# Gated linear attention block with adaptive normalization, output projection and residual

A Trainium2 kernel in Tile, and a series of changes to it. Each change is traced through the code, then its result is given.

The kernel normalizes and modulates `x`, then projects it to q, k and a decay gate, with most operands split into high and low `float32r` parts that are multiplied as the three products of `PAIRS`. A main sequence of 48 steps follows: steps 0 to 31 compute v and the output gate for head `s // 8` and token tile `s % 8`, and steps 32 to 47 compute the output projection, the residual and the final normalization. After each of the eight `kt` groups of matmuls in a step, `run_hooks` runs the functions that `hooks(s)` listed for that position, so the attention pipeline runs `LAG` steps behind the projection. Both pools have `bufs=1`, so each tag is one slot that passes on when its last access is done, and reads and writes of one tile are ordered as the code lists them.

## The inputs

The reference program's inputs, by name, type and shape:

~~~text
x: float32 [1, 1024, 1024]
c: float32 [1, 1024]
ada_w: float32 [1, 1024, 3072]
ada_b: float32 [1, 3072]
norm_g: float32 [1, 1024]
gla_w_in: float32 [1, 1024, 3088]
gla_w_alpha: float32 [1, 16, 512]
gla_b_alpha: float32 [1, 512]
gla_norm_g: float32 [1, 256]
gla_w_out: float32 [1, 1024, 1024]
dsw_w_in: float32 [0, 1024, 10240]
dsw_w_out: float32 [0, 1024, 1024]
rel_bias: float32 [32, 16]
final_g: float32 [1024]
~~~

## The kernel

This version passes the check below.

~~~python
import math
import concourse.bass as bass
import concourse.tile as tile
from concourse import mybir
from concourse._compat import with_exitstack
F32 = mybir.dt.float32
F32R = mybir.dt.float32r
U8 = mybir.dt.uint8
AF = mybir.ActivationFunctionType
ALU = mybir.AluOpType
D = 1024
NT = 8
NH = 4
EPS = 1e-6
QS = 128 ** -0.5
LAG = 4
LNEXP = "natural_log_exp_and_others"
@with_exitstack
def gla_block(ctx, tc, x, c, ada_w, ada_b, norm_g, w_in, w_alpha, b_alpha, gn_g, w_out, final_g, out):
    nc = tc.nc
    pe, act, dve, pool, sync = nc.tensor, nc.scalar, nc.vector, nc.gpsimd, nc.sync
    sb = ctx.enter_context(tc.tile_pool(name="sb", bufs=1))
    ps = ctx.enter_context(tc.tile_pool(name="ps", bufs=1, space=bass.MemoryType.PSUM))
    ctx.enter_context(tc.manual_schedule())
    cnt = [0]
    def T(tag, shape, dt=F32):
        cnt[0] += 1
        return sb.tile(shape, dt, name=f"{tag}_{cnt[0]}", tag=tag)
    def P(tag, shape=(128, 512)):
        cnt[0] += 1
        return ps.tile(list(shape), F32, name=f"p{tag}_{cnt[0]}", tag="p" + tag)
    def f(ap):
        return ap.bitcast(F32)
    x, ada_w, ada_b, w_in, w_out = x[0], ada_w[0], ada_b[0], w_in[0], w_out[0]
    xt = x.rearrange("(t p) d -> t p d", p=128)
    ot = out[0].rearrange("(t p) d -> t p d", p=128)
    ada4 = ada_w.rearrange("(k p) (s c) -> p k s c", p=128, s=3)
    wink = w_in.rearrange("(k p) c -> k p c", p=128)
    winp = w_in.rearrange("(k p) c -> p k c", p=128)
    woutk = w_out.rearrange("(k p) c -> k p c", p=128)
    rows = T("rows", [38, 128])
    sync.dma_start(rows[0:8, :], c[0].rearrange("(a b) -> a b", b=128))
    act.dma_start(rows[8:16, :], norm_g[0].rearrange("(a b) -> a b", b=128))
    act.dma_start(rows[16:32, :], ada_b[0:2048].rearrange("(a b) -> a b", b=128))
    act.dma_start(rows[32:34, :], gn_g[0].rearrange("(a b) -> a b", b=128))
    act.dma_start(rows[34:38, :], b_alpha[0].rearrange("(a b) -> a b", b=128))
    XS, ADA, WRAW = {}, {}, {}
    def load_x(t):
        XS[t] = T(f"x{t % 4}", [128, D])
        sync.dma_start(XS[t], xt[t])
    def load_ada(kt, j):
        a = T(f"qk{j + 2 * (kt % 2)}1", [128, 4, 2, 128])
        ADA[kt, j] = a
        for s in range(2):
            sync.dma_start(a[:, :, s, :], ada4[:, 4 * j:4 * j + 4, s, kt * 128:(kt + 1) * 128])
    def load_w(kt):
        for i in range(2):
            WRAW[kt, i] = T(f"raw{2 * (kt % 2) + i}", [128, 512])
            sync.dma_start(WRAW[kt, i], wink[kt, :, 512 * i:512 * i + 512])
    for t in range(4):
        load_x(t)
    load_ada(0, 0)
    load_ada(0, 1)
    load_w(0)
    ident = T("ident", [128, 128])
    pool.memset(ident, 1.0)
    pool.affine_select(ident, ident, pattern=[[1, 128]], base=0, channel_multiplier=-1,
                       compare_op=ALU.is_equal, fill=0.0)
    ones = T("ones", [128, 128])
    dve.memset(ones, 1.0)
    mh = T("mh", [128, 4])
    dve.memset(mh, -0.5)
    ptr = P("tr")
    pe.transpose(ptr[:, 0:38], rows, ident[:38, :38])
    cols = T("cols", [128, 38])
    dve.tensor_copy(cols, ptr[:, 0:38])
    cact = T("cact", [128, 8])
    act.activation(cact, cols[:, 0:8], AF.Silu)
    act.preload_act_table_set(LNEXP)
    bsc1 = T("bsc1", [128, 8])
    dve.tensor_scalar(bsc1, cols[:, 24:32], 1.0, None, op0=ALU.add)
    gcol = cols[:, 32:34]
    bcol = cols[:, 34:38]
    scol = T("scol", [128, 8])
    tcol = T("tcol", [128, 8])
    ss = T("ss", [128, 8])
    rst = T("rst", [128, 8])
    def rms_x(t):
        jk = T("hl7" if t < 4 else "G", [128, D])
        u = ss[:, t:t + 1]
        act.activation(jk, XS[t], AF.Square, accum_out=u)
        dve.tensor_scalar(u, u, 1.0 / D, EPS, op0=ALU.mult, op1=ALU.add)
        pool.tensor_tensor(rst[:, t:t + 1], u, mh[:, 0:1], op=ALU.pow)
        dve.tensor_scalar(XS[t], XS[t], rst[:, t:t + 1], None, op0=ALU.mult)
    ACC = {}
    def mod_acc(kt, j):
        if j == 0:
            ACC[kt] = [T(f"{n}{kt % 2}", [128, 256]) for n in ("Sf", "AT")]
        for kk in range(4 * j, 4 * j + 4):
            a = ADA[kt, j][:, kk % 4].rearrange("p s c -> p (s c)")
            acc = ACC[kt][kk % 2]
            if kk < 2:
                dve.tensor_scalar(acc, a, cact[:, kk:kk + 1], None, op0=ALU.mult)
            else:
                dve.scalar_tensor_tensor(acc, a, cact[:, kk:kk + 1], acc, op0=ALU.mult, op1=ALU.add)
        if j == 1:
            dve.tensor_tensor(ACC[kt][0], ACC[kt][0], ACC[kt][1], op=ALU.add)
    def mod_mm(kt):
        pm = P("md")
        acc = ACC[kt][0]
        pe.matmul(pm[:, 0:1], acc[:, 0:128], ones[:, 0:1], start=True, stop=True)
        pe.matmul(pm[:, 1:2], acc[:, 128:256], ones[:, 0:1], start=True, stop=True)
        dve.tensor_tensor(tcol[:, kt:kt + 1], pm[:, 0:1], cols[:, 16 + kt:17 + kt], op=ALU.add)
        dve.scalar_tensor_tensor(scol[:, kt:kt + 1], pm[:, 1:2], bsc1[:, kt:kt + 1],
                                 cols[:, 8 + kt:9 + kt], op0=ALU.add, op1=ALU.mult)
    HH, HL = {}, {}
    HP = {}
    def h_tr(kt, half, bank):
        p = HP[kt, half] = P(bank)
        for i in range(4):
            pe.transpose(p[:, i * 128:(i + 1) * 128], XS[4 * half + i][:, kt * 128:(kt + 1) * 128], ident)
    def h_hi(kt, half):
        if half == 0:
            HH[kt] = T(f"hh{kt}", [128, D], F32R)
            HL[kt] = T(f"hl{kt}", [128, D], F32R)
        t = HP[kt, half, "t"] = T(f"Shl{kt % 2}", [128, 512])
        act.activation(t, HP[kt, half], AF.Identity, scale=scol[:, kt:kt + 1], bias=tcol[:, kt:kt + 1])
        act.activation(HH[kt][:, 512 * half:512 * half + 512], t, AF.Copy)
    def h_lo(kt, half):
        hs = slice(512 * half, 512 * half + 512)
        dve.tensor_tensor(HL[kt][:, hs], HP[kt, half, "t"], f(HH[kt][:, hs]), op=ALU.subtract)
    def h_tile(kt, half, bank):
        h_tr(kt, half, bank)
        h_hi(kt, half)
        h_lo(kt, half)
    WH, WL = {}, {}
    def w_split(kt):
        WH[kt] = T(f"wa{2 * kt}", [128, D], F32R)
        WL[kt] = T(f"wa{2 * kt + 1}", [128, D], F32R)
        for i in range(2):
            cs = slice(512 * i, 512 * i + 512)
            act.activation(WH[kt][:, cs], WRAW[kt, i], AF.Copy)
            pool.tensor_tensor(WL[kt][:, cs], WRAW[kt, i], f(WH[kt][:, cs]), op=ALU.subtract)
    PAIRS = ((0, 0), (0, 1), (1, 0))
    def proj_pass(p, kt, half, m, j):
        hs = slice(512 * half, 512 * half + 512)
        w = (WH, WL, WH)[j][kt]
        h = (HH, HH, HL)[j][kt]
        pe.matmul(p, w[:, m * 128:(m + 1) * 128], h[:, hs],
                  start=(kt == 0 and j == 0), stop=(kt == 7 and j == 2))
    QK = {}
    def evac_qk(p, m, half, eng):
        h, isk = m % 4, m // 4
        if (h, half) not in QK:
            QK[h, half] = T(f"qk{h}{half}", [128, 2, 512])
        dst = QK[h, half][:, isk, :]
        if eng == "a":
            act.activation(dst, p, AF.Copy, scale=1.0 if isk else QS)
        elif isk:
            dve.tensor_copy(dst, p)
        else:
            dve.tensor_scalar(dst, p, QS, None, op0=ALU.mult)
    for t in range(4):
        rms_x(t)
    mod_acc(0, 0)
    mod_acc(0, 1)
    h_tr(0, 0, "tr")
    mod_mm(0)
    load_ada(1, 0)
    load_ada(1, 1)
    load_w(1)
    h_hi(0, 0)
    mod_acc(1, 0)
    h_lo(0, 0)
    w_split(0)
    mod_acc(1, 1)
    M6 = [0, 4, 1, 5, 2, 6]
    mp = {m: P(f"m{i}") for i, m in enumerate(M6)}
    for kt in range(8):
        if kt < 6:
            load_ada(kt + 2, 0)
            load_ada(kt + 2, 1)
            load_w(kt + 2)
        for m in M6:
            proj_pass(mp[m], kt, 0, m, 0)
        if kt < 7:
            h_tr(kt + 1, 0, "tr")
            w_split(kt + 1)
        for m in M6:
            proj_pass(mp[m], kt, 0, m, 1)
        if kt < 7:
            mod_mm(kt + 1)
            h_hi(kt + 1, 0)
            if kt < 6:
                mod_acc(kt + 2, 0)
            h_lo(kt + 1, 0)
            if kt < 6:
                mod_acc(kt + 2, 1)
        for m in M6:
            proj_pass(mp[m], kt, 0, m, 2)
    for i, m in enumerate(M6):
        evac_qk(mp[m], m, 0, "ad"[i % 2])
    for t in range(4, 8):
        load_x(t)
    gw = T("ATf0", [128, 8, 16])
    act.dma_start(gw, winp[:, :, 2048:2064])
    war = T("qk30", [128, 512])
    dve.memset(war, 0.0)
    for q0 in (0, 32, 64, 96):
        act.dma_start(war[q0:q0 + 16, :], w_alpha[0])
    WG = T("wg", [128, 8, 128], F32R)
    WA = T("WA", [128, 512], F32R)
    zz = T("ATf1", [128, 128])
    pool.memset(zz, 0.0)
    dve.tensor_copy(WG, zz.rearrange("p (o m) -> p o m", o=1).to_broadcast([128, 8, 128]))
    for q0 in (0, 32, 96):
        act.activation(WG[:, :, q0:q0 + 16], gw, AF.Copy)
    dve.tensor_tensor(WG[:, :, 64:80], gw, f(WG[:, :, 0:16]), op=ALU.subtract)
    act.activation(WA, war, AF.Copy)
    dve.tensor_tensor(WA[32:64, :], war[32:64, :], f(WA[32:64, :]), op=ALU.subtract)
    G = T("G", [128, D], F32R)
    for t in range(4, 8):
        rms_x(t)
    def g_mm(half, bank):
        p = P(bank)
        hs = slice(512 * half, 512 * half + 512)
        for kt in range(8):
            pe.matmul(p, WG[:, kt, :], HH[kt][:, hs], start=kt == 0, stop=False)
            pe.matmul(p, WG[:, kt, :], HL[kt][:, hs], start=False, stop=kt == 7)
        act.activation(G[:, hs], p, AF.Copy)
        dve.tensor_tensor(G[96:128, hs], p[96:128, :], f(G[96:128, hs]), op=ALU.subtract)
    for i, m in enumerate((3, 7)):
        p = P(f"m{i}")
        for kt in range(8):
            for j in range(3):
                proj_pass(p, kt, 0, m, j)
            if kt % 2 == 1:
                k1 = 4 * i + kt // 2
                h_tile(k1, 1, ("tr", "m4")[k1 % 2])
        evac_qk(p, m, 0, "ad"[i])
    g_mm(0, "md")
    RING = ["x0", "x1", "x2", "x3", "wa0", "wa1", "wa2", "wa3"]
    WP, WPR = {}, {}
    def load_piece(b, kt, slot=None):
        if slot is None:
            r = T(f"raw{kt % 4 if kt < 6 else kt - 6}", [128, 512])
        else:
            if slot not in WPR:
                WPR[slot] = T(slot, [128, 2, 512])
            r = WPR[slot][:, kt % 2, :]
        WPR[b, kt] = r
        if b < 4:
            sync.dma_start(r[:, 0:256], wink[kt, :, 1024 + 256 * b:1280 + 256 * b])
            sync.dma_start(r[:, 256:512], wink[kt, :, 2064 + 256 * b:2320 + 256 * b])
        else:
            sync.dma_start(r, woutk[kt, :, 512 * (b - 4):512 * (b - 4) + 512])
    def scale_piece(b, kt):
        r = WPR[b, kt]
        dve.scalar_tensor_tensor(r, r, gcol[:, kt % 2:kt % 2 + 1],
                                 GB[:, 512 * (b - 4):512 * (b - 4) + 512], op0=ALU.mult, op1=ALU.mult)
    def conv_piece(b, kt):
        w = T(RING[kt], [128, 2, 512], F32R)
        WP[b, kt] = w
        r = WPR[b, kt]
        act.activation(w[:, 0, :], r, AF.Copy)
        eng = dve if kt in (0, 1, 3, 5, 7) else pool
        eng.tensor_tensor(w[:, 1, :], r, f(w[:, 0, :]), op=ALU.subtract)
    p3, p7 = P("m2"), P("m3")
    for kt in range(8):
        for j in range(3):
            proj_pass(p3, kt, 1, 3, j)
            proj_pass(p7, kt, 1, 7, j)
    evac_qk(p3, 3, 1, "a")
    evac_qk(p7, 7, 1, "d")
    for kt in range(4):
        load_piece(0, kt)
    for kt in range(4):
        conv_piece(0, kt)
        load_piece(0, kt + 4)
    g_mm(1, "md")
    mp = {m: P(b) for b, m in zip(("m0", "m1", "m4", "m5", "tr", "md"), M6)}
    for kt in range(8):
        for j in range(3):
            for m in M6:
                proj_pass(mp[m], kt, 1, m, j)
        if kt in (1, 2):
            conv_piece(0, 2 * kt + 2)
            conv_piece(0, 2 * kt + 3)
    for i, m in enumerate(M6):
        evac_qk(mp[m], m, 1, "ad"[i % 2])
    rs = T("rs", [128, 256])
    pool.memset(rs, 1.0)
    for s in range(2):
        pool.memset(rs[:, 128 * s:128 * s + 1], 0.0)
    mask = T("mask", [128, 128], U8)
    mf = T("D3", [128, 128])
    pool.memset(mf, 1.0)
    pool.affine_select(mf, mf, pattern=[[1, 128]], base=0, channel_multiplier=-1,
                       compare_op=ALU.is_ge, fill=0.0)
    dve.tensor_copy(mask, mf)
    ATF = [T(f"ATf{i}", [128, 128]) for i in range(2)]
    for i in range(2):
        pool.memset(ATF[i], 0.0)
    ET = T("wa14", [128, 4, 256])
    KT = T("wa15", [128, 2, 2, 256], F32R)
    SF = [T(f"Sf{i}", [128, 256]) for i in range(2)]
    dec = T("dec", [128, 32])
    oss = T("oss", [128, 32])
    ors = T("ors", [128, 32])
    V, OG, X, SHL, KD = {}, {}, {}, {}, {}
    def c4(ap):
        return ap.rearrange("p (c i) -> p c i", i=64)
    def e_head(u):
        h, half, o = u // 4, (u % 4) // 2, 256 * (u % 2)
        pz = P("tr")
        ts = slice(256 * (u % 4), 256 * (u % 4) + 256)
        pe.matmul(pz[:, :256], WA[:, 128 * h:128 * h + 128], G[:, ts], start=True, stop=True)
        t1, t2 = ET[:, 0, :], ET[:, 1, :]
        dve.tensor_scalar(t2, pz[:, :256], bcol[:, h:h + 1], 0.0, op0=ALU.add, op1=ALU.min)
        act.activation(t1, pz[:, :256], AF.Abs, bias=bcol[:, h:h + 1])
        act.activation(t1, t1, AF.Exp, scale=-1.0)
        act.activation(t1, t1, AF.Ln, bias=1.0)
    def e_scan(u):
        t1, t2, B, D1 = (ET[:, i, :] for i in range(4))
        dve.tensor_tensor(t2, t2, t1, op=ALU.subtract)
        dve.tensor_tensor_scan(B, rs, t2, 0.0, op0=ALU.mult, op1=ALU.add)
        B4 = c4(B)
        dve.tensor_tensor(c4(D1), B4, B4[:, :, 32:33].to_broadcast([128, 4, 64]), op=ALU.subtract)
        Xf = T("wa7", [128, 896])
        X[u] = Xf
        Q = Xf[:, 0:384].rearrange("p (s i) -> p s i", s=2)
        B2 = B.rearrange("p (s i) -> p s i", s=2)
        dve.tensor_tensor(Q[:, :, 64:128], B2[:, :, 64:128], B2[:, :, 32:33].to_broadcast([128, 2, 64]),
                          op=ALU.subtract)
        kd = T("D3", [128, 256])
        KD[u] = kd
        pool.tensor_tensor(kd.rearrange("p (s i) -> p s i", s=2),
                           B2[:, :, 127:128].to_broadcast([128, 2, 128]), B2, op=ALU.subtract)
    def e_exp(u):
        B, D1 = ET[:, 2, :], ET[:, 3, :]
        Xf, kd = X[u], KD[u]
        Q = Xf[:, 0:384].rearrange("p (s i) -> p s i", s=2)
        q4 = Xf[:, 0:384].rearrange("p (s a i) -> p s a i", s=2, a=3)
        B2 = B.rearrange("p (s i) -> p s i", s=2)
        act.activation(Xf[:, 640:896], B, AF.Exp, scale=1 / 16)
        act.activation(q4[:, :, 0:3:2, :], D1.rearrange("p (s a i) -> p s a i", s=2, a=2), AF.Exp, scale=1 / 16)
        act.activation(Q[:, :, 64:128], Q[:, :, 64:128], AF.Exp, scale=1 / 16)
        act.activation(Xf[:, 384:640], D1, AF.Exp, scale=-1 / 16)
        act.activation(kd, kd, AF.Exp, scale=1 / 16)
        act.activation(dec[:, 2 * u:2 * u + 2], B2[:, :, 127], AF.Exp, scale=1 / 16)
    def e_mul(u):
        h, half, o = u // 4, (u % 4) // 2, 256 * (u % 2)
        q = QK[h, half][:, 0, o:o + 256]
        k = QK[h, half][:, 1, o:o + 256]
        Xf, kd = X[u], KD[u]
        Q = Xf[:, 0:384].rearrange("p (s i) -> p s i", s=2)
        q2 = q.rearrange("p (s i) -> p s i", s=2)
        dve.tensor_tensor(Xf[:, 640:896], Xf[:, 640:896], q, op=ALU.mult)
        dve.tensor_tensor(Q[:, :, 0:128], Q[:, :, 0:128], q2, op=ALU.mult)
        dve.tensor_tensor(Q[:, :, 128:192], Q[:, :, 128:192], q2[:, :, 64:128], op=ALU.mult)
        dve.tensor_tensor(Xf[:, 384:640], Xf[:, 384:640], k, op=ALU.mult)
        dve.tensor_tensor(kd, kd, k, op=ALU.mult)
    def e_split(u):
        Xf = X[u]
        xh = T(f"wa{8 + u % 2}", [128, 896], F32R)
        xl = T(f"wa{10 + u % 2}", [128, 896], F32R)
        act.activation(xh, Xf, AF.Copy)
        pool.tensor_tensor(xl, Xf, f(xh), op=ALU.subtract)
        X[u] = (xh, xl)
    def e_kt(u):
        p = P("md")
        for s in range(2):
            pe.transpose(p[:, 128 * s:128 * s + 128], KD[u][:, 128 * s:128 * s + 128], ident)
        kt = KT[:, u % 2]
        act.activation(kt[:, 0, :], p[:, :256], AF.Copy)
        dve.tensor_tensor(kt[:, 1, :], p[:, :256], f(kt[:, 0, :]), op=ALU.subtract)
    def mm3(p, a, b, first=True, last=True):
        for j, (i0, i1) in enumerate(PAIRS):
            pe.matmul(p, a[i0], b[i1], start=first and j == 0, stop=last and j == 2)
    ATH, PO = {}, {}
    def gla_at(n):
        u, s = n // 2, n % 2
        p = P("m0")
        mm3(p[:, 0:192], [a[:, 384 + 128 * s:512 + 128 * s] for a in X[u]],
            [a[:, 192 * s:192 * s + 192] for a in X[u]])
        at = ATF[n % 2]
        dve.copy_predicated(at[0:64, :], mask[0:64, :], p[0:64, 0:128])
        dve.copy_predicated(at[64:128, 64:128], mask[64:128, 64:128], p[64:128, 128:192])
        a = T(f"AT{n % 2}", [128, 2, 128], F32R)
        ATH[n] = a
        dve.tensor_copy(a[:, 0, :], at)
        dve.tensor_tensor(a[:, 1, :], at, f(a[:, 0, :]), op=ALU.subtract)
    def vt(n):
        v = V[n // 2]
        return [v[:, n % 2, 0, :], v[:, n % 2, 1, :]]
    def gla_kv(n):
        if n % 8 == 7:
            return
        u, s = n // 2, n % 2
        p = P("m1")
        kt = KT[:, u % 2]
        mm3(p[:, :256], [kt[:, i, 128 * s:128 * s + 128] for i in range(2)], vt(n))
        sf, so = SF[(n + 1) % 2], SF[n % 2]
        if n % 8 == 0:
            dve.tensor_copy(sf, p[:, :256])
        else:
            dve.scalar_tensor_tensor(sf, so, dec[:, n:n + 1], p[:, :256], op0=ALU.mult, op1=ALU.add)
        sh = T(f"Shl{n % 2}", [128, 2, 256], F32R)
        SHL[n + 1] = sh
        act.activation(sh[:, 0, :], sf, AF.Copy)
        pool.tensor_tensor(sh[:, 1, :], sf, f(sh[:, 0, :]), op=ALU.subtract)
    def gla_o(n):
        u, s = n // 2, n % 2
        p = P(("m4", "m5")[n % 2])
        PO[n] = p
        a = ATH[n]
        inter = n % 8 != 0
        if inter:
            mm3(p[:, :256], [X[u][i][:, 640 + 128 * s:768 + 128 * s] for i in range(2)],
                [SHL[n][:, i, :] for i in range(2)], last=False)
        mm3(p[:, :256], [a[:, 0, :], a[:, 1, :]], vt(n), first=not inter)
        act.activation(p[:, 256:512], p[:, :256], AF.Square, accum_out=oss[:, n:n + 1])
        dve.tensor_scalar(oss[:, n:n + 1], oss[:, n:n + 1], 1.0 / 256, EPS, op0=ALU.mult, op1=ALU.add)
        pool.tensor_tensor(ors[:, n:n + 1], oss[:, n:n + 1], mh[:, 0:1], op=ALU.pow)
    def gla_og(n):
        og = OG[n // 4][:, n % 4, :]
        dve.scalar_tensor_tensor(og, PO[n][:, :256], ors[:, n:n + 1], og, op0=ALU.mult, op1=ALU.mult)
    def og_tag(b):
        return f"wa{12 + b}" if b < 2 else f"qk{b // 2 - 1}{b % 2}"
    VB = ["m2", "m3"]
    def vr_evac(n, p):
        if n % 2 == 0:
            V[n // 2] = T(f"wa{4 + n // 2 % 3}", [128, 2, 2, 256], F32R)
        if n % 4 == 0:
            OG[n // 4] = T(og_tag(n // 4), [128, 4, 256])
        v = V[n // 2][:, n % 2]
        act.activation(v[:, 0, :], p[:, 0:256], AF.Copy)
        dve.tensor_tensor(v[:, 1, :], p[:, 0:256], f(v[:, 0, :]), op=ALU.subtract)
        act.activation(OG[n // 4][:, n % 4, :], p[:, 256:512], AF.Copy)
    def silu(b):
        o = OG[b].rearrange("p a e -> p (a e)")
        act.activation(o, o, AF.Silu)
        act.preload_act_table_set(LNEXP)
    GB = T("wg", [128, D])
    GA = {}
    def gate_init():
        pool.memset(GB, 0.0)
        sync.dma_start(GB[0:1, :], ada_b[2048:3072].rearrange("(o d) -> o d", o=1))
    def gate_load(i):
        GA[i] = T(f"raw{i % 4}", [128, 512])
        kk, j = i // 2, i % 2
        sync.dma_start(GA[i], ada_w[kk * 128:(kk + 1) * 128, 2048 + 512 * j:2560 + 512 * j])
    def gate_acc(i):
        kk, j = i // 2, i % 2
        g = GB[:, 512 * j:512 * j + 512]
        dve.scalar_tensor_tensor(g, GA[i], cact[:, kk:kk + 1], g, op0=ALU.mult, op1=ALU.add)
    def gate_bc(i):
        p = P("tr")
        pe.matmul(p, ones, GB[:, 512 * i:512 * i + 512], start=True, stop=True)
        dve.tensor_copy(GB[:, 512 * i:512 * i + 512], p)
    OT = {}
    def o_tr(t):
        oh = T(f"hh{t}", [128, 8, 128], F32R)
        ol = T(f"hl{t}", [128, 8, 128], F32R)
        OT[t] = (oh, ol)
        for g in range(2):
            p = P(("tr", "md")[g])
            for i in range(4):
                e = 4 * g + i
                src = OG[(e // 2) * 2 + t // 4][:, t % 4, 128 * (e % 2):128 * (e % 2) + 128]
                pe.transpose(p[:, 128 * i:128 * i + 128], src, ident)
            hi = oh[:, 4 * g:4 * g + 4, :].rearrange("p a b -> p (a b)")
            lo = ol[:, 4 * g:4 * g + 4, :].rearrange("p a b -> p (a b)")
            act.activation(hi, p, AF.Copy)
            dve.tensor_tensor(lo, p, f(hi), op=ALU.subtract)
    XRT = ["qk30", "G", "qk31", "wa7", "wa4", "wa5", "wa6", "wa8"]
    XR = {}
    def load_xr(t):
        XR[t] = T(XRT[t], [128, D])
        sync.dma_start(XR[t], xt[t])
    def hooks(s):
        H = {}
        def at(k, fn, *a):
            H.setdefault(k, []).append((fn, a))
        n = s - LAG
        u = (s - 2) // 2
        if s % 4 == 1 and 5 <= s <= 33:
            at(4, silu, s // 4 - 1)
        if 0 <= u < 16:
            if s % 2 == 0:
                at(0, e_head, u)
                at(3, e_scan, u)
                at(4, e_exp, u)
                at(6, e_mul, u)
            else:
                at(0, e_split, u)
                at(3, e_kt, u)
        if 0 <= n < 32:
            at(1, gla_at, n)
            at(2, gla_kv, n)
            at(5, gla_o, n)
        if 0 <= n - 2 < 32:
            at(1, gla_og, n - 2)
        b, t = s // 8, s % 8
        if b < 5:
            xs = f"qk{b}0" if b < 4 else "wa10"
            if t == 5:
                for k in range(4):
                    at(5, load_piece, b + 1, k)
            if t == 6:
                at(0, load_piece, b + 1, 4, xs)
                at(0, load_piece, b + 1, 5, xs)
            if t == 7:
                for k in range(6):
                    at(k + 2, conv_piece, b + 1, k)
                at(4, load_piece, b + 1, 6)
                at(5, load_piece, b + 1, 7)
            if b >= 3:
                if t == 6:
                    for k in range(4):
                        at(4 + k, scale_piece, b + 1, k)
                if t == 7:
                    at(0, scale_piece, b + 1, 4)
                    at(1, scale_piece, b + 1, 5)
        if t == 0 and 1 <= b < 6:
            for k in (6, 7):
                if b >= 4:
                    at(k - 6, scale_piece, b, k)
                at(k - 6, conv_piece, b, k)
        if s < 5:
            for i in range(4):
                if s > 0:
                    at(i, gate_acc, 4 * (s - 1) + i)
                if s < 4:
                    at(4, gate_load, 4 * s + i)
            if s == 0:
                at(0, gate_init)
        if s == 5:
            at(2, gate_bc, 0)
            at(6, gate_bc, 1)
        if s >= 31 and s < 39:
            at(5, o_tr, s - 31)
        if s >= 32 and s < 40:
            at(4, load_xr, s - 32)
        return H
    def run_hooks(H, k):
        for fn, a in H.get(k, ()):
            fn(*a)
    for s in range(32):
        H = hooks(s)
        t = s % 8
        p = P(VB[s % 2])
        for kt in range(8):
            w = WP[s // 8, kt]
            for j, (hi, wi) in enumerate(PAIRS):
                h = (HH, HL)[hi][kt]
                pe.matmul(p, h[:, 128 * t:128 * t + 128], w[:, wi, :],
                          start=(kt == 0 and j == 0), stop=(kt == 7 and j == 2))
            run_hooks(H, kt)
        vr_evac(s, p)
    fg = None
    for s in range(32, 48):
        H = hooks(s)
        a, t = (s - 32) // 8, s % 8
        p = P(VB[s % 2])
        for kt in range(8):
            w = WP[4 + a, kt]
            mm_o = OT[t]
            for j, (oi, wi) in enumerate(PAIRS):
                pe.matmul(p, mm_o[oi][:, kt, :], w[:, wi, :],
                          start=(kt == 0 and j == 0), stop=(kt == 7 and j == 2))
            run_hooks(H, kt)
        xr = XR[t]
        cs = slice(512 * a, 512 * a + 512)
        dve.tensor_tensor(xr[:, cs], p, xr[:, cs], op=ALU.add)
        if s == 36:
            fg = T("wa9", [128, D])
            sync.dma_start(fg, bass.AP(tensor=final_g.tensor, offset=final_g.offset, ap=[[0, 128], [1, D]]))
        if a == 1:
            fss = T(f"fs{t % 2}", [128, 4])
            jk = T("wa10" if t % 2 else "wa11", [128, D])
            act.activation(jk, xr, AF.Square, accum_out=fss[:, 0:1])
            dve.tensor_scalar(fss[:, 1:2], fss[:, 0:1], 1.0 / D, EPS, op0=ALU.mult, op1=ALU.add)
            pool.tensor_tensor(fss[:, 2:3], fss[:, 1:2], mh[:, 0:1], op=ALU.pow)
            dve.scalar_tensor_tensor(xr, xr, fss[:, 2:3], fg, op0=ALU.mult, op1=ALU.mult)
            sync.dma_start(ot[t], xr)
_INS = ["x", "c", "ada_w", "ada_b", "norm_g", "gla_w_in", "gla_w_alpha", "gla_b_alpha", "gla_norm_g",
        "gla_w_out", "final_g"]
def kernel(**inputs):
    import numpy as np
    import concourse.bacc as bacc
    from concourse.bass_utils import run_bass_kernel_spmd as run
    nc = bacc.Bacc("TRN2", target_bir_lowering=False, num_devices=1)
    arrays, args = {}, []
    for n in _INS:
        a = np.ascontiguousarray(inputs[n])
        arrays["in_" + n] = a
        args.append(nc.dram_tensor("in_" + n, a.shape, mybir.dt.from_np(a.dtype), kind="ExternalInput").ap())
    o = nc.dram_tensor("out_0", (1, 1024, 1024), F32, kind="ExternalOutput").ap()
    with tile.TileContext(nc) as tc:
        gla_block(tc, *args, o)
    r = run(nc, [arrays], core_ids=[0])
    return r.results[0]["out_0"]
~~~

## The check

Each version is built for the chip and then run in the instruction-level simulator with its race detector on. The run must end, and the outputs must be finite and agree with the reference within bounds. A version can fail by a data race (a PSUM bank conflict among them), a semaphore race, a deadlock, NaN or inf, wrong values, a read of memory that it has not written, or a refusal by the build. The simulator fills memory that was never written with NaN and refuses most reads of bytes that still belong to an earlier tile. Tile gives a tile its slot at its first write; tiles of one tag take their slots in the order in which the code first writes them, while other ready work may be reordered; a deadlock over slots is found when the kernel is built.

## Change 1, to the kernel above

~~~diff
--- before.py
+++ after.py
@@ -454,10 +454,11 @@
         kk, j = i // 2, i % 2
         g = GB[:, 512 * j:512 * j + 512]
         dve.scalar_tensor_tensor(g, GA[i], cact[:, kk:kk + 1], g, op0=ALU.mult, op1=ALU.add)
-    def gate_bc(i):
-        p = P("tr")
-        pe.matmul(p, ones, GB[:, 512 * i:512 * i + 512], start=True, stop=True)
-        dve.tensor_copy(GB[:, 512 * i:512 * i + 512], p)
+    def gate_bc():
+        for i in range(2):
+            p = P("tr")
+            pe.matmul(p, ones, GB[:, 512 * i:512 * i + 512], start=True, stop=True)
+            dve.tensor_copy(GB[:, 512 * i:512 * i + 512], p)
     OT = {}
     def o_tr(t):
         oh = T(f"hh{t}", [128, 8, 128], F32R)
@@ -535,9 +536,8 @@
                     at(4, gate_load, 4 * s + i)
             if s == 0:
                 at(0, gate_init)
-        if s == 5:
-            at(2, gate_bc, 0)
-            at(6, gate_bc, 1)
+        if s == 6:
+            at(1, gate_bc)
         if s >= 31 and s < 39:
             at(5, o_tr, s - 31)
         if s >= 32 and s < 40:
~~~

The change merges the two `gate_bc` calls into one function that loops over both halves of `GB`, and runs it once in step 6 at hook 1 instead of twice in step 5. Two things are to be checked: whether the `ptr` slot passes from `e_head` through both loop rounds without a circular wait, and whether each half of `GB` holds every `gate_acc` sum before its matmul and the broadcast before `scale_piece`.

The PSUM pool has `bufs=1`, so `ptr` is a single slot. In step 6, hook 0 runs `e_head(2)`: one matmul writes `pz`, and `dve.tensor_scalar` and the `AF.Abs` activation read it. These two need that matmul, the `bcol` column written before step 0 and the `ET` slices that `e_scan(1)` read in step 4. At hook 1 the matmul of round 0 waits for these two reads, its `dve.tensor_copy` waits for that matmul, and the matmul of round 1 waits for that copy. The next holder is `e_head(3)` in step 8. Every wait points to earlier code, so no circle closes.

`gate_init` fills `GB` in step 0, and `gate_acc` runs for indices 0 to 15 in steps 1 to 4, eight times per half. Both matmuls stand in step 6, so each reads a finished half, and `ones` puts its column sums into all 128 partitions. `scale_piece` first reads columns 0 to 511 in step 30 and columns 512 to 1023 in step 38, after both copies.

Verdict: it passes the check.

Result: the version passed the check.

## Change 2, to the kernel above

~~~diff
--- before.py
+++ after.py
@@ -484,8 +484,8 @@
             H.setdefault(k, []).append((fn, a))
         n = s - LAG
         u = (s - 2) // 2
-        if s % 4 == 1 and 5 <= s <= 33:
-            at(4, silu, s // 4 - 1)
+        if s % 4 == 0 and 4 <= s <= 32:
+            at(0, silu, s // 4 - 1)
         if 0 <= u < 16:
             if s % 2 == 0:
                 at(0, e_head, u)
~~~

The change moves each `silu` call from hook 4 of steps with `s % 4 == 1` to hook 0 of the preceding step. Two things are to be checked: whether all four slices of `OG[b]` are written by `vr_evac` before `silu(b)` reads them and are multiplied by `gla_og` only afterwards, and whether the `LNEXP` table set is active again before the `Exp` and `Ln` of `e_head`.

`vr_evac(n)` writes slice `n % 4` of `OG[n // 4]` at the end of step `n`, so the four slices of `OG[b]` are written at the ends of steps 4b to 4b+3. `silu(b)` now runs at hook 0 of step 4b+4, after the last of them; for `b = 7` that is step 32, after `vr_evac(31)` closed step 31. `gla_og(4b)` runs at hook 1 of step 4b+6, and the other three slices follow one step apart. Each slice is therefore written, passed through `AF.Silu`, and multiplied, in that order.

`hooks` appends `silu` before `e_head`, so in steps 4, 8, up to 32 hook 0 lists the `AF.Silu` activation, then `act.preload_act_table_set(LNEXP)`, then `AF.Abs`, `AF.Exp` and `AF.Ln`. `LNEXP` names `natural_log_exp_and_others`. The Trainium skill, page "ScalarE: Activation LUTs", states that this set holds both exp and ln, and that a compiler pass puts a load before every activation that needs one. The right table is active for both functions.

Verdict: it passes the check.

Result: the version passed the check.

## Change 3, on top of change 1

~~~diff
--- before.py
+++ after.py
@@ -1,4 +1,4 @@
-import math
+from contextlib import ExitStack
 import concourse.bass as bass
 import concourse.tile as tile
 from concourse import mybir
@@ -254,17 +254,21 @@
             sync.dma_start(r[:, 256:512], wink[kt, :, 2064 + 256 * b:2320 + 256 * b])
         else:
             sync.dma_start(r, woutk[kt, :, 512 * (b - 4):512 * (b - 4) + 512])
-    def scale_piece(b, kt):
-        r = WPR[b, kt]
-        dve.scalar_tensor_tensor(r, r, gcol[:, kt % 2:kt % 2 + 1],
-                                 GB[:, 512 * (b - 4):512 * (b - 4) + 512], op0=ALU.mult, op1=ALU.mult)
     def conv_piece(b, kt):
         w = T(RING[kt], [128, 2, 512], F32R)
         WP[b, kt] = w
         r = WPR[b, kt]
-        act.activation(w[:, 0, :], r, AF.Copy)
-        eng = dve if kt in (0, 1, 3, 5, 7) else pool
-        eng.tensor_tensor(w[:, 1, :], r, f(w[:, 0, :]), op=ALU.subtract)
+        if b >= 4:
+            dve.scalar_tensor_tensor(r, r, gcol[:, kt % 2:kt % 2 + 1],
+                                     GB[:, 512 * (b - 4):512 * (b - 4) + 512], op0=ALU.mult, op1=ALU.mult)
+        if kt in (1, 4, 6) and b < 4:
+            dve.tensor_copy(w[:, 0, :], r)
+        else:
+            act.activation(w[:, 0, :], r, AF.Copy)
+        if kt in (3, 7) and b < 4:
+            dve.tensor_tensor(w[:, 1, :], r, f(w[:, 0, :]), op=ALU.subtract)
+        else:
+            pool.tensor_tensor(w[:, 1, :], r, f(w[:, 0, :]), op=ALU.subtract)
     p3, p7 = P("m2"), P("m3")
     for kt in range(8):
         for j in range(3):
@@ -316,8 +320,8 @@
         ts = slice(256 * (u % 4), 256 * (u % 4) + 256)
         pe.matmul(pz[:, :256], WA[:, 128 * h:128 * h + 128], G[:, ts], start=True, stop=True)
         t1, t2 = ET[:, 0, :], ET[:, 1, :]
+        act.activation(t1, pz[:, :256], AF.Abs, bias=bcol[:, h:h + 1])
         dve.tensor_scalar(t2, pz[:, :256], bcol[:, h:h + 1], 0.0, op0=ALU.add, op1=ALU.min)
-        act.activation(t1, pz[:, :256], AF.Abs, bias=bcol[:, h:h + 1])
         act.activation(t1, t1, AF.Exp, scale=-1.0)
         act.activation(t1, t1, AF.Ln, bias=1.0)
     def e_scan(u):
@@ -485,8 +489,8 @@
             H.setdefault(k, []).append((fn, a))
         n = s - LAG
         u = (s - 2) // 2
-        if s % 4 == 1 and 5 <= s <= 33:
-            at(4, silu, s // 4 - 1)
+        if s % 4 == 0 and 4 <= s <= 32:
+            at(0, silu, s // 4 - 1)
         if 0 <= u < 16:
             if s % 2 == 0:
                 at(0, e_head, u)
@@ -500,8 +504,7 @@
             at(1, gla_at, n)
             at(2, gla_kv, n)
             at(5, gla_o, n)
-        if 0 <= n - 2 < 32:
-            at(1, gla_og, n - 2)
+            at(7, gla_og, n)
         b, t = s // 8, s % 8
         if b < 5:
             xs = f"qk{b}0" if b < 4 else "wa10"
@@ -516,18 +519,9 @@
                     at(k + 2, conv_piece, b + 1, k)
                 at(4, load_piece, b + 1, 6)
                 at(5, load_piece, b + 1, 7)
-            if b >= 3:
-                if t == 6:
-                    for k in range(4):
-                        at(4 + k, scale_piece, b + 1, k)
-                if t == 7:
-                    at(0, scale_piece, b + 1, 4)
-                    at(1, scale_piece, b + 1, 5)
         if t == 0 and 1 <= b < 6:
-            for k in (6, 7):
-                if b >= 4:
-                    at(k - 6, scale_piece, b, k)
-                at(k - 6, conv_piece, b, k)
+            at(0, conv_piece, b, 6)
+            at(1, conv_piece, b, 7)
         if s < 5:
             for i in range(4):
                 if s > 0:
~~~

The change folds `scale_piece` into `conv_piece`, redistributes its copies and subtractions among engines, reorders `e_head`, moves `silu` and `gla_og` earlier, and swaps an import. Two things are to be checked: whether `silu` finishes on each `OG` slice before `gla_og` multiplies it, and whether each piece with `b >= 4` is scaled once by the finished `GB` before its high and low parts are formed.

`vr_evac(4b+3)` writes the last slice of `OG[b]` at the end of step 4b+3, and `silu(b)` runs at hook 0 of step 4b+4. `gla_o(n)` runs at hook 5 of step n+4 and `gla_og(n)` at hook 7 of it, so the earliest multiplication in `OG[b]`, `gla_og(4b)`, stands seven hooks after `silu(b)`. Every slice is activated before it is multiplied.

No call of `scale_piece` is left, and `conv_piece(b, kt)` is listed once per piece for `b` of 1 and more: `kt` 0 to 5 in step 8b-1, 6 and 7 in step 8b. For `b` 4 and 5 these are steps 31, 32, 39 and 40, long after `gate_bc` in step 6 finished `GB`. Inside, `dve.scalar_tensor_tensor` rewrites `r`, `act.activation` reads it into `w[:, 0, :]`, and `pool.tensor_tensor` reads both. For `b < 4` only the engines differ; the high part still precedes its subtraction.

In `e_head` the two swapped lines both read `pz` but write separate slices, `t1` and `t2`. No line uses `math`.

Verdict: it passes the check.

Result: the version passed the check.

## Change 4, on top of change 3

~~~diff
--- before.py
+++ after.py
@@ -1,4 +1,4 @@
-from contextlib import ExitStack
+import math
 import concourse.bass as bass
 import concourse.tile as tile
 from concourse import mybir
@@ -504,7 +504,8 @@
             at(1, gla_at, n)
             at(2, gla_kv, n)
             at(5, gla_o, n)
-            at(7, gla_og, n)
+        if 0 <= n - 2 < 32:
+            at(1, gla_og, n - 2)
         b, t = s // 8, s % 8
         if b < 5:
             xs = f"qk{b}0" if b < 4 else "wa10"
~~~

The change moves `gla_og` from hook 7 of its own `gla_o` step to hook 1 two steps later, and swaps the `ExitStack` import for `math`. Two things are to be checked: whether `gla_og` reads `PO[n]` before `gla_o(n + 2)` first writes the same `pm4` or `pm5` slot, and whether every `OG` slice that `o_tr` transposes has been multiplied by then.

`PO[n]` is a tile of `pm4` for even `n` and of `pm5` for odd `n`, one slot each, so `gla_o(n + 2)` takes the slot of `PO[n]`. That call stands at hook 5 of step n+6, where its `mm3` makes the first write. `gla_og(n)` now stands at hook 1 of the same step, four hooks earlier. The read of `PO[n]` is listed before the slot passes on, so the write waits for it and the read waits for nothing behind it.

`silu(b)` runs at hook 0 of step 4b+4, and `gla_og(4b)` now runs in step 4b+6, so the activation still comes first. `o_tr(t)` runs at hook 5 of step 31+t and reads the slices of `n` equal to t, 8+t, 16+t and 24+t. The last of these is multiplied at hook 1 of step 30+t, one step before. For `t = 7` that is step 37 against step 38, and the condition `0 <= n - 2 < 32` admits every index up to 31. Nothing in the file uses `math` or `ExitStack`.

Verdict: it passes the check.

Result: the version passed the check.

## Change 5, to the kernel above

~~~diff
--- before.py
+++ after.py
@@ -499,8 +499,7 @@
             at(1, gla_at, n)
             at(2, gla_kv, n)
             at(5, gla_o, n)
-        if 0 <= n - 2 < 32:
-            at(1, gla_og, n - 2)
+            at(7, gla_og, n)
         b, t = s // 8, s % 8
         if b < 5:
             xs = f"qk{b}0" if b < 4 else "wa10"
~~~

The change moves `gla_og(n)` from hook 1 two steps after `gla_o(n)` to hook 7 of the same step as `gla_o(n)`. Two things are to be checked: whether `ors[:, n:n + 1]` and `PO[n]` are complete when `gla_og(n)` reads them, and whether `silu(n // 4)` is applied to the `OG` slice before `gla_og(n)` multiplies it.

`gla_o(n)` runs at hook 5 of step n+4: its `mm3` calls fill `PO[n][:, :256]`, and `pool.tensor_tensor` writes `ors[:, n:n + 1]`. `gla_og(n)` follows at hook 7 and reads both after their writers. The slot of `PO[n]` passes to `gla_o(n + 2)` two steps later. The first place holds.

`silu(b)` stands at hook 4 of step 4b+5, because `s % 4 == 1` and `s // 4 - 1` is b. `gla_og(4b)` now stands at hook 7 of step 4b+4, before it. Call the projected gate g: slice 0 of `OG[b]` first becomes o·r·g, and then `silu(b)`, which covers all four slices, turns it into silu(o·r·g) instead of o·r·silu(g). `gla_og(4b+1)` comes at hook 7 of step 4b+5, after `silu(b)`, so slices 1 to 3 are right.

The damaged slices have `n` equal to 0, 4, up to 28, which are token tiles 0 and 4 in all four heads. `o_tr(0)` and `o_tr(4)` pass them to the output projection, so output rows 0 to 127 and 512 to 639 are finite but wrong.

Verdict: it gives wrong values.

Result: the version gave wrong values.

~~~text
output 0 (1, 1024, 1024): relative error 2.103e-01 (under 2e-2 is asked for); farthest at (0, 597, 888): -1.0647094249725342 for 2.8900063037872314
~~~
